# A change to a kernel

A Trainium2 kernel in raw Bass. Each change is traced through the code before it is run; then its result is given, and at the end why.

## The inputs

From the reference program:

~~~python
D_MODEL = 1024
BATCH = 1
SEQ = 512
DEPTH = 2
DEC_BATCH = 8
DEC_SEQ = 8
PAST_LEN = 256
PAGE_SIZE = 128
N_META = 16
N_EVEN = (DEPTH + 1) // 2
N_ODD = DEPTH // 2
A_HEAD_DIM = 64
A_HEADS = (D_MODEL // 2) // A_HEAD_DIM
A_KV_HEADS = 2
IDX_HEADS = 4
IDX_DIM = 64
TOPK_MAX = 256
META_BONUS = 1e30
Q_BLOCK = 128
ROPE_THETA = 500000.0
ROPE_FRAC = 4
DN_DK = 128
DN_DV = 128
DN_HEADS = (D_MODEL // 2) // DN_DV
CONV_W = 4
HG_DK = 128
HG_HEADS = D_MODEL // HG_DK
HG_DV = D_MODEL // HG_HEADS
CHUNK = 64
D_FF = 4 * D_MODEL
A_Q_W = A_HEADS * A_HEAD_DIM
A_KV_W = A_KV_HEADS * A_HEAD_DIM
IDX_Q_W = IDX_HEADS * IDX_DIM
DN_QK_W = DN_HEADS * DN_DK
DN_V_W = DN_HEADS * DN_DV
CONV_DIM = 2 * DN_QK_W + DN_V_W
EVEN_SPLITS = (A_Q_W, A_KV_W, A_KV_W, IDX_Q_W, IDX_DIM, IDX_HEADS, CONV_DIM, DN_HEADS, DN_HEADS, DN_V_W)
EVEN_IN = A_Q_W + 2 * A_KV_W + IDX_Q_W + IDX_DIM + IDX_HEADS + CONV_DIM + 2 * DN_HEADS + DN_V_W
EVEN_OUT = A_Q_W + DN_V_W
HG_F = HG_HEADS * HG_DK
~~~

The reference program's inputs, by name, type and shape:

~~~text
x_prompt: float32 [1, 512, 1024]
x_sample: float32 [8, 8, 1024]
cache_k: float32 [1, 20, 128, 2, 64]
cache_v: float32 [1, 20, 128, 2, 64]
cache_ik: float32 [1, 20, 128, 64]
state_conv: float32 [1, 8, 3, 1536]
state_delta: float32 [1, 8, 4, 128, 128]
state_hgrn: float32 [1, 8, 8, 128, 128]
page_table: int32 [8, 2]
meta: float32 [16, 1024]
ln_mix: float32 [2, 1024]
ln_ffn: float32 [2, 1024]
ln_final: float32 [1024]
w_in_e: float32 [1, 1024, 3148]
w_out_e: float32 [1, 1024, 1024]
dn_conv: float32 [1, 4, 1536]
dn_a_log: float32 [1, 4]
dn_dt_bias: float32 [1, 4]
dn_norm: float32 [1, 128]
w_in_o: float32 [1, 1024, 4096]
w_out_o: float32 [1, 1024, 1024]
hg_lb: float32 [2, 1024]
hg_norm: float32 [1, 128]
w_up: float32 [2, 1024, 4096]
w_down: float32 [2, 4096, 1024]
~~~

## The kernel

This version passes the check below. Parts that the changes do not touch are left out, as marked.

~~~python
from contextlib import ExitStack
import numpy as np
import concourse.bass as bass
from concourse import mybir
F32 = mybir.dt.float32
F32R = mybir.dt.float32r
I32 = mybir.dt.int32
ALU = mybir.AluOpType
ACT = mybir.ActivationFunctionType
AX = mybir.AxisListType
P = 128
D = 1024
KT = D // P
NS, QS = 8, 8
SAMP = NS * QS
META = 16
HEAD = SAMP + META
SEQ = 512
T = HEAD + SEQ
HALF = T // 2
NT = 1 + SEQ // P
# ... lines 22 to 29 left out
HGH = 8
CONV_W = 4
NSEG = NS + 1
EPS = 1e-6
NEG = -3.0e38
K_PROMPT = SEQ // 4 - META
# ... lines 36 to 48 left out
HC = 64
def constant_table():
# ... lines 51 to 60 left out
    parts["rotT"] = rot.T
    pos = np.concatenate([PAST + np.tile(np.arange(QS), NS), np.arange(META + SEQ)]).astype(np.float32)
    inv = (np.float32(500000.0) ** (-np.arange(half, dtype=np.float32) / np.float32(half))).astype(np.float32)
    ang = (pos[None, :] * inv[:, None]).astype(np.float32).astype(np.float64)
    cos, sin = np.ones((P, T)), np.zeros((P, T))
# ... lines 66 to 70 left out
    seg = np.full(P, -1)
    seg[:SAMP] = np.arange(SAMP) // QS
    seg[SAMP:HEAD] = NS
    same = (seg[:, None] == seg[None, :]) & (seg[:, None] >= 0)
# ... lines 75 to 79 left out
    sm = np.zeros((P, NSEG))
    sm[np.arange(HEAD), seg[:HEAD]] = 1
    parts["seg"] = sm
# ... lines 83 to 99 left out
    keep = np.ones((P, T))
    keep[:, 0:SAMP:QS] = 0
    keep[:, SAMP] = 0
    keep[:, HEAD::HC] = 0
# ... lines 104 to 111 left out
def hybrid_step(nc, x, consts, keep, at, w, wsmall, vecs, stconv, sdelta, shgrn, kvpages, ptab,
                y, krows, vrows, ikrows, convo_p, convo_s, delta_p, delta_s, hgrn_p, hgrn_s):
    ctx = ExitStack()
    with ctx:
# ... lines 116 to 119 left out
        ps = ctx.enter_context(nc.psum_tensor("ps", [P, 8, 512], F32))
# ... lines 121 to 124 left out
        NSPLIT, NX = 2 * 2 * KT * P, KT * T
        x_lo, hid, _, wsp, x_hi = overlay(("x_lo", [P, KT, T], F32R), ("hid", [P, 2, GROUP, T], F32R),
                                          ("gap", [P, NARENA - NX - NSPLIT - 2 * GROUP * T], F32),
                                          ("wsp", [P, 2, 2, KT * P], F32R), ("x_hi", [P, KT, T], F32R))
        xn = sb("xn", [P, KT, T])
        arena = sb("arena", [P, NARENA])
        h = sb("h", [P, KT, T])
# ... lines 132 to 134 left out
        sq = sb("sq", [P, 2, T])
        rn = sb("rn", [P, T])
# ... lines 137 to 140 left out
        def C(name):
            a, n = at[name]
            return cst[:, a:a + n]
# ... lines 144 to 159 left out
        proj = region(0, 24, T)
        M = 24 * T
        NSCR = 6816
        ct2 = region(M + NSCR, 2, T)
# ... lines 164 to 166 left out
        def sg(name):
            if name not in S:
                S[name] = sem(name)
            return S[name]
# ... lines 171 to 200 left out
        def act_square(n, k):
# ... lines 202 to 210 left out
            nc.scalar.activation(sq[:, k % 2, :], h[:, k, :], ACT.Square).then_inc(sg("norm_sq"), 1)
        def add_squares(eng, n):
            for k in range(1, KT - 1):
                c = (KT - 2) * n + k
                eng.wait_ge(sg("norm_sq"), KT * n + k + 1)
                if k == 1:
                    if n:
                        eng.wait_ge(sg("x_f"), KT * n)
                    eng.tensor_tensor(rn[:, :], sq[:, 0, :], sq[:, 1, :], ALU.add).then_inc(sg("norm_add"), 1)
                else:
                    eng.wait_ge(sg("norm_add"), c - 1)
                    eng.tensor_tensor(rn[:, :], rn[:, :], sq[:, k % 2, :], ALU.add).then_inc(sg("norm_add"), 1)
        def act_norm(n):
            nc.scalar.wait_ge(sg("norm_mm"), n + 1)
            act_root(rn[:, :], ps[:, 6:8, 0:HALF], 1.0 / D, C("eps"), "norm_ln", "norm_rt")
# ... lines 226 to 233 left out
        def pe_norm(n):
# ... lines 235 to 237 left out
            for last, v in enumerate((rn[:, :], sq[:, 1, :])):
                if last:
                    nc.tensor.wait_ge(sg("norm_sq"), KT * (n + 1))
                for e in range(2):
                    mm = nc.tensor.matmul(ps[:, 6 + e, 0:HALF], C("ones"), v[:, e * HALF:(e + 1) * HALF],
                                          start=(not last), stop=bool(last))
            mm.then_inc(sg("norm_mm"), 1)
        def dve_norm(n, dst):
            nc.vector.wait_ge(sg("norm_rt"), n + 1)
            for k in range(KT + 1):
                if k < KT:
                    ins = nc.vector.scalar_tensor_tensor(out=dst[:, k, :], in0=h[:, k, :],
                                                         scalar=vec[:, V_LN + 8 * n + k:V_LN + 8 * n + k + 1],
                                                         in1=rn[:, :], op0=ALU.mult, op1=ALU.mult)
# ... lines 252 to 254 left out
        def act_x_hi(src, k, ready, n):
            nc.scalar.wait_ge(sg(ready), n)
            nc.scalar.activation(x_hi[:, k, :], src[:, k, :], ACT.Copy).then_inc(sg("x_hi"), 1)
# ... lines 258 to 265 left out
        def act_w_hi(base, per, i, j):
# ... lines 267 to 269 left out
            nc.scalar.activation(wsp[:, j % 2, 0, :], ring[:, j % SLOTS, :], ACT.Copy).then_inc(w_hi, 1)
# ... lines 271 to 346 left out
        def act_ffn(n, u0, more=True):
            def step(i, last, squares=False):
                for j in range(STEP):
                    if j < STEP - 2 or not last:
                        act_w_hi(u0, STEP, i, j + 2)
                    if j < GROUP:
                        nc.scalar.wait_ge(sg("hid_sq"), 4 * GROUP * n + GROUP * i + j + 1)
                        nc.scalar.activation(hid[:, 0, j, :], sq[:, j % 2, :], ACT.Copy).then_inc(sg("hid_hi"), 1)
# ... lines 355 to 388 left out
        xn0 = region(M, KT, T)
        wsm = region(M + KT * T, KT, SMALL)
        def G(n):
            return gates[:, n, :].rearrange("p (t h) -> p t h", t=NT)
        def bct(v):
            return v.rearrange("p (o h) -> p o h", o=1).to_broadcast([P, NT, 4])
# ... lines 395 to 408 left out
        def act_small():
# ... lines 410 to 416 left out
            nc.scalar.activation(G(G_B), G(G_B), ACT.Ln, bias=C("one")).then_inc(sg("gate_act"), 1)
        ROPED = list(range(IK0, 24))
        def pe_rope(n):
# ... lines 420 to 422 left out
            for e in range(2):
                mm = nc.tensor.matmul(ps[:, 4 + e, 0:HALF], C("rotT"), proj[:, ROPED[n], e * HALF:(e + 1) * HALF],
                                      start=True, stop=True)
            mm.then_inc(sg("rope_mm"), 1)
        def pool_rope():
            for n, m in enumerate(ROPED):
                nc.gpsimd.wait_ge(sg("rope_mm"), n + 1)
                nc.gpsimd.tensor_tensor(proj[:, m, :], proj[:, m, :], C("cos"), ALU.mult).then_inc(sg("rope_c"), 1)
        def dve_rope(n, link):
            m = ROPED[n]
            nc.vector.wait_ge(sg("rope_mm"), n + 1)
            link(nc.vector.tensor_tensor(pairs(sq[:, n % 2, :]), ps[:, 4:6, 0:HALF], pairs(C("sin")), ALU.mult),
# ... lines 435 to 457 left out
        def act_tap(m):
            nc.scalar.wait_ge(bank_free, CONV_AT + m + 3)
            nc.scalar.activation(ct2[:, m % 2, SAMP:T], proj[:, m, SAMP:T], ACT.Copy, scale=tap(m, 3))\
                .then_inc(sg("conv_t"), 1)
        def dve_conv(m, link):
            nc.vector.wait_ge(sg("conv_t"), m + 1)
            for j in (2, 1, 0):
                d = 3 - j
                link(nc.vector.scalar_tensor_tensor(out=ct2[:, m % 2, SAMP + d:T], in0=proj[:, m, SAMP:T - d],
                                                    scalar=tap(m, j), in1=ct2[:, m % 2, SAMP + d:T],
                                                    op0=ALU.mult, op1=ALU.add))
            link(nc.vector.tensor_copy(ctail[:, m, :], proj[:, m, T - 3:T]), "conv_p")
# ... lines 470 to 473 left out
        l2r = [rn[:, :], ct2[:, 0, :]]
        def act_l2_squares(pair):
# ... lines 476 to 478 left out
            for n in (2 * pair, 2 * pair + 1):
                if n >= 2:
                    nc.scalar.wait_ge(sg("l2_mm"), n - 1)
                nc.scalar.activation(sq[:, n % 2, :], proj[:, n, :], ACT.Square).then_inc(sg("l2_sq"), 1)
        def act_l2_roots(pair):
            for n in (2 * pair, 2 * pair + 1):
# ... lines 485 to 487 left out
                sc_, b = (float(P), C("eps128")) if n < 4 else (1.0, C("eps"))
                act_root(l2r[n % 2], ps[:, 4 + 2 * (n % 2):6 + 2 * (n % 2), 0:HALF], sc_, b, "l2_ln", "l2_rt")
        def pe_l2(pair):
            if pair == 0:
                nc.tensor.wait_ge(sg("idx_rel"), IDX_HEADS * (NT - 1))
            for n in (2 * pair, 2 * pair + 1):
# ... lines 494 to 496 left out
                for e in range(2):
                    mm = nc.tensor.matmul(ps[:, 4 + 2 * (n % 2) + e, 0:HALF], C("ones"),
# ... lines 499 to 509 left out
        at_s = [region(GD + 5120, 4, P)] + [in_xn(4 * T + 512 * e) for e in range(4)]
        st = region(16 * T, 4, NS * P)
# ... lines 512 to 514 left out
        XL = [region(M + 6144, 4, P), rn[:, 0:512].rearrange("p (h c) -> p h c", h=4)]
# ... lines 516 to 518 left out
        egl = sb("egl", [P, NT, 4, NSEG])
# ... lines 520 to 525 left out
        def nseg(t):
            return NSEG if t == 0 else 1
        def pe_gdn_prep():
# ... lines 529 to 531 left out
            for t in range(NT):
# ... lines 533 to 537 left out
                nc.tensor.matmul(ps[0:R, 4, 0:4], C("cum" + v)[0:R, 0:R], g, start=True, stop=True)
                nc.tensor.matmul(ps[0:R, 4, 4:8], C("rest" + v)[0:R, 0:R], g, start=True, stop=True)
                ends = C("seg")[0:R, :] if t == 0 else C("one")[0:R, :]
                for hd in range(DNH):
                    mm = nc.tensor.matmul(ps[:, 4, 16 + NSEG * hd:16 + NSEG * hd + nseg(t)],
                                          g[:, hd:hd + 1].to_broadcast([R, P]), ends, start=True, stop=True)
# ... lines 544 to 547 left out
                for hd in range(DNH):
                    mm = nc.tensor.matmul(bank(5, P, R)[:, hd], g[:, hd:hd + 1].to_broadcast([R, P]),
                                          C("cum" + v)[0:R, 0:R], start=True, stop=True)
# ... lines 551 to 555 left out
                for hd in range(DNH):
                    nc.tensor.matmul(bank(6, R, R)[:, hd], kT(hd, t), qT(hd, t), start=True, stop=True)
                    nc.tensor.matmul(bank(7, R, R)[:, hd], kT(hd, t), kT(hd, t), start=True, stop=True)
                    mm = nc.tensor.transpose(bank(0, R)[:, hd], kT(hd, t), C("ident"))
                mm.then_inc(sg("gd_c"), 1)
        def dve_gdn_prep(link):
            nc.vector.wait_ge(sg("conv_out"), 32)
            for t in range(NT):
# ... lines 564 to 567 left out
                for hd in range(DNH):
                    ins = nc.vector.scalar_tensor_tensor(out=dec[e][0:R, hd, 0:R], in0=bank(5, R, R)[:, hd],
                                                         scalar=gcol[0:R, t, hd:hd + 1],
                                                         in1=C("decm" + v)[0:R, 0:R], op0=ALU.subtract, op1=ALU.add)
# ... lines 572 to 586 left out
        def act_gdn_prep():
            for t in range(NT):
# ... lines 589 to 591 left out
                nc.scalar.activation(egl[:, t, :, 0:nseg(t)],
                                     ps[:, 4, 16:16 + 4 * NSEG].rearrange("p (h s) -> p h s", h=4)[:, :, 0:nseg(t)],
# ... lines 594 to 600 left out
                for hd in range(DNH):
                    ins = nc.scalar.activation(kd[t][0:R, hd, :], bank(0, R)[:, hd], ACT.Copy,
# ... lines 603 to 606 left out
        def pool_inv():
            for n, (l, t) in enumerate(INV):
# ... lines 609 to 615 left out
                m = C(f"lev{l}")[0:R, 0:R].rearrange("p (o c) -> p o c", o=1).to_broadcast([R, 4, R])
                nc.gpsimd.tensor_tensor(XL[n % 2][0:R, :, 0:R], X[t][0:R, :, 0:R], m, ALU.mult)\
                    .then_inc(sg("inv_xl"), 1)
        def pe_inv():
            nc.tensor.wait_ge(sg("l2_rt"), 8)
            nc.tensor.wait_ge(sg("gd_kd"), NT)
            for n in range(len(INV) + 1):
                if n < len(INV):
# ... lines 624 to 634 left out
                    else:
                        if n >= 2:
                            nc.tensor.wait_ge(sg("inv_used"), n - 1)
                        for hd in range(DNH):
                            mm = nc.tensor.transpose(bank(2 + 2 * (n % 2), R, R)[:, hd], XL[n % 2][0:R, hd, 0:R],
                                                     C("ident")[0:R, 0:R])
# ... lines 641 to 655 left out
        def act_inv():
            nc.scalar.wait_ge(sg("gd_qk"), NT)
            for n, (l, t) in enumerate(INV):
                R = ROWS[t]
                if l:
# ... lines 661 to 663 left out
                    nc.scalar.activation(P1[n % 2][0:R, :, 0:R], bank(n % 2, R, R), ACT.Copy)\
                        .then_inc(sg("inv_p1"), 1)
        def dve_inv(link):
            for n, (l, t) in enumerate(INV):
                R = ROWS[t]
                nc.vector.wait_ge(sg("inv_2"), n + 1)
                if l == 0:
                    i4 = C("ident")[0:R, 0:R].rearrange("p (o c) -> p o c", o=1).to_broadcast([R, 4, R])
# ... lines 672 to 688 left out
        vmask = region(M, NSEG, P)
        oT = region(M + 2560, 4, T)
        def pe_gdn_scan():
# ... lines 692 to 702 left out
            for hd in range(DNH):
                mm = nc.tensor.transpose(bank(1, HEAD)[:, hd], rT[:, hd, 0:HEAD], C("ident"))
            mm.then_inc(sg("sc_r"), 1)
            for t in range(NT):
                R = ROWS[t]
                if t:
                    for hd in range(DNH):
                        nc.tensor.matmul(bank(1, R)[:, hd], proj[:, 8 + hd, COL0[t]:COL0[t] + R], C("ident"),
# ... lines 711 to 744 left out
        def pool_gdn_scan():
            nc.gpsimd.wait_ge(sg("sc_vn"), 1)
            for hd in range(DNH):
                if hd:
                    nc.gpsimd.wait_ge(sg("sc_kvm"), hd)
                nc.gpsimd.tensor_tensor(vmask[0:HEAD], vnew[0:HEAD, hd:hd + 1, :].to_broadcast([HEAD, NSEG, P]),
                                        C("seg")[0:HEAD, :].rearrange("p (s o) -> p s o", o=1)
                                        .to_broadcast([HEAD, NSEG, P]), ALU.mult).then_inc(sg("sc_vm"), 1)
        def act_gdn_scan():
            for t in range(NT):
                R = ROWS[t]
                nc.scalar.wait_ge(sg("sc_r"), t + 1)
                nc.scalar.activation(rbuf[0:R], bank(1, R), ACT.Copy).then_inc(sg("sc_rb"), 1)
# ... lines 758 to 762 left out
                for hd in range(DNH):
                    ins = nc.scalar.activation(vnew[0:R, hd, :], bank(2, R)[:, hd], ACT.Copy,
# ... lines 765 to 797 left out
        def gate_norm(eng, nh, o, z, nv, tag, base_bank):
            if eng == "act":
                for n in range(nh):
# ... lines 801 to 804 left out
                    nc.scalar.activation(sq[:, n % 2, :], o["v"](n), ACT.Square).then_inc(sg(tag + "_sq"), 1)
# ... lines 806 to 808 left out
                    act_root(rn[:, :], ps[:, base_bank:base_bank + 2, 0:HALF], 1.0 / P, C("eps"), tag + "_ln",
# ... lines 810 to 814 left out
            if eng == "pe":
                for n in range(nh):
# ... lines 817 to 819 left out
                    for e in range(2):
                        mm = nc.tensor.matmul(ps[:, base_bank + e, 0:HALF], C("ones"),
# ... lines 822 to 824 left out
            for n in range(nh):
                nc.vector.wait_ge(sg(tag + "_rt"), n + 1)
                dlink(nc.vector.scalar_tensor_tensor(out=o["v"](n), in0=o["v"](n), scalar=vec[:, nv:nv + 1],
                                                     in1=rn[:, :], op0=ALU.mult, op1=ALU.mult), tag + "_x")
# ... lines 829 to 911 left out
        def dve_choose(i, link):
# ... lines 913 to 915 left out
            hide = C("causal") if t else C("newb")[v]
# ... lines 917 to 932 left out
            link(nc.vector.tensor_tensor_scan(c_, C("one")[v].to_broadcast([R, W - a]), e_, 0.0,
# ... lines 934 to 939 left out
            if t:
# ... lines 941 to 945 left out
                link(nc.vector.tensor_tensor(d, d, C("causal"), ALU.min), "chosen")
            else:
# ... lines 948 to 951 left out
                link(nc.vector.tensor_tensor(d, d, C("newb")[v], ALU.min), "chosen")
        def pe_expand(a):
# ... lines 954 to 957 left out
            nc.tensor.matmul(ps[:, 7, 0:PAST + HEAD], C("expand")[0:SAMP, P * a:P * (a + 1)], sbias[0:SAMP, :],
# ... lines 959 to 965 left out
        pT = [xflat[:, 4 * T + 640 * e:4 * T + 640 * (e + 1)].rearrange("p (u c) -> p u c", u=5) for e in range(2)]
        on = xflat[:, 4 * T + 1280:4 * T + 1792]
# ... lines 968 to 1016 left out
        def pe_turn(n):
# ... lines 1018 to 1022 left out
            for u, (K, c) in enumerate(key_tiles(it)):
                tb, tc = turned(it, u)
                mm = nc.tensor.transpose(ps[0:K, tb, tc:tc + P], lm[n % 2][:, c:c + K], C("ident"))
# ... lines 1026 to 1058 left out
        def pe_o_turn(n):
# ... lines 1060 to 1067 left out
            if ITEMS[n][0] == "p":
                for u in range(4):
                    mm = nc.tensor.transpose(ps[:, 7, P * u:P * (u + 1)], on[:, P * u:P * (u + 1)], C("ident"))
            else:
                mm = nc.tensor.transpose(ps[0:HD, 7, 0:P], on[:, 0:HD], C("ident"))
# ... lines 1073 to 1092 left out
        def dve_attention(link, choice):
            for n in range(len(ITEMS) + 2):
# ... lines 1095 to 1103 left out
                if n < len(ITEMS):
                    it = ITEMS[n]
                    W = width(it)
                    b = bias[it[1]] if it[0] == "p" else ebias[:, it[2], :] if it[0] == "s" else C("metab")
# ... lines 1108 to 1132 left out
                if n - 2 in DONE:
# ... lines 1134 to 1138 left out
                    if it[0] == "p":
                        rs = rsum[:, it[1] % 2, :]
                        link(nc.vector.reciprocal(rs, rs))
                        link(nc.vector.tensor_tensor(on.rearrange("p (h c) -> p h c", h=8),
                                                     ps[:, 6, :].rearrange("p (h c) -> p h c", h=8),
                                                     rs.rearrange("p (h o) -> p h o", o=1)
                                                     .to_broadcast([P, 8, HD]), ALU.mult), "o_ev")
# ... lines 1146 to 1149 left out
        def act_attention():
            for n in range(len(ITEMS) + 2):
# ... lines 1152 to 1163 left out
                if 1 <= n <= len(ITEMS):
# ... lines 1165 to 1171 left out
                    else:
                        u, N = (1, min(it[1], 3)) if it[0] == "p" else (0, 2)
                        nc.scalar.activation(pT[m % 2][:, u:u + N, :].rearrange("p u c -> p (u c)"),
                                             ps[:, 4, 0:P * N], ACT.Copy).then_inc(sg("pr_ev_a"), 1)
                if n - 1 in SAMPLE_AT:
                    act_scores(NT - 1, [SAMPLE_AT.index(n - 1)])
                if n - 2 in DONE:
                    it, d = ITEMS[n - 2], DONE.index(n - 2)
                    nc.scalar.wait_ge(sg("o_tr"), d + 1)
                    if it[0] == "p":
                        nc.scalar.activation(xn[:, 0:4, COL0[it[1]]:COL0[it[1]] + P],
                                             ps[:, 7, :].rearrange("p (u c) -> p u c", u=4), ACT.Copy)\
                            .then_inc(sg("mix_a"), 1)
                        continue
                    for e in range(2):
# ... lines 1187 to 1194 left out
                        ins = nc.scalar.activation(dst, src, ACT.Copy)
# ... lines 1196 to 1210 left out
        def act_even():
            for u in range(U_EVEN):
# ... lines 1213 to 1215 left out
                act_evacuate(Units.even, 0, u, proj[:, m, :], ACT.Copy)
# ... lines 1217 to 1222 left out
                if u == CONV_AT + 12:
                    nc.scalar.preload_act_table_set("natural_log_exp_and_others")
# ... lines 1225 to 1262 left out
        v5 = region(M, NT, HGH * P)
        kkall = region(M + NT * HGH * P, HGH, T)
        EARLY = (B - M - NT * HGH * P) // T
        HB = M + NT * HGH * P + HGH * T
        at5 = [region(HB + NT * P * e, NT, P) for e in range(2)]
        kd5 = region(HB + 2 * NT * P, NT, P)
        hsp = region(HB + 3 * NT * P, SEQ // HC, P)
        HC0 = HB + 3 * NT * P + SEQ // HC * P
        hmask = region(HC0, NSEG, P)
        hst = [region(HC0 + NSEG * P + NS * P * e, NS, P) for e in range(2)]
        qe = region(HC0 + NSEG * P + 2 * NS * P, T)
        xt = [xn[:, k, :] for k in range(KT)]
        cb, dd, ee, kdT = (xt[0], xt[1]), (xt[2], xt[3]), (xt[4], xt[5]), (xt[6], xt[7])
        xe = [sq[:, 0, :], sq[:, 1, :]]
        hp_fin = spb[:, 0:HGH * P].rearrange("p (h c) -> p h c", h=HGH)
        oT5 = region(0, HGH, T)
        ecl = sb("ecl", [P, 2, NSEG + SEQ // HC])
        FROM = [0, 0, 0, SAMP, HEAD, HEAD]
        def v_bank(a, t):
            return (NT * a + t) % 8
        def pe_values5():
            for j in range(VUNITS):
                a, q = j // 4, j % 4
                nc.tensor.wait_ge(w_lo, Units.values + j + 1)
                nc.tensor.wait_ge(bank_free, Units.values + 2)
                wh, wl = wsp[:, j % 2, 0, :], wsp[:, j % 2, 1, :]
                for t in range(NT):
                    if a and q == 0 and v_bank(a, t) < NT:
                        nc.tensor.wait_ge(sg("v_out"), v_bank(a, t) + 1)
                    c = slice(COL0[t], COL0[t] + ROWS[t])
                    for k in range(2):
                        for x, w_ in ((x_hi, wh), (x_hi, wl), (x_lo, wh)):
                            mm = nc.tensor.matmul(ps[0:ROWS[t], v_bank(a, t), :], x[:, 2 * q + k, c],
                                                  w_[:, 512 * k:512 * (k + 1)],
                                                  start=(q == 0 and k == 0 and x is x_hi and w_ is wh),
                                                  stop=(q == 3 and k == 1 and x is x_lo))
                mm.then_inc(w_used, 1)
        def act_values5():
            for j in range(VUNITS):
                if j < VUNITS - 2:
                    act_w_hi(Units.values, VUNITS, 0, j + 2)
                if j < EARLY:
                    nc.scalar.wait_ge(bank_free, Units.values + 2)
                    act_sigmoids(j)
                a, q = j // 4, j % 4
                if q == 3:
                    nc.scalar.wait_ge(w_used, Units.values + j + 1)
                    for t in range(NT):
                        nc.scalar.activation(v5[0:ROWS[t], t, 512 * a:512 * (a + 1)], ps[0:ROWS[t], v_bank(a, t), :],
                                             ACT.Copy).then_inc(sg("v_out"), 1)
        def lower_bounds():
            dlink(nc.vector.tensor_tensor(lbv[:, 0, :], vec[:, V_LB1:V_LB1 + 8], vec[:, V_LB0:V_LB0 + 8],
                                          ALU.subtract))
            dlink(nc.vector.tensor_scalar(lbv[:, 1, :], lbv[:, 0, :], -1.0, None, ALU.mult), "lb_diff")
        def blocks(v, l):
            b = 1 << l
            return v[:, FROM[l]:T].rearrange("p (n o b) -> p n o b", o=2, b=b)
        NL = HLEVELS + 1
        def ends(v):
            out = []
            for a, n, c in ((0, NS, QS), (SAMP, 1, META), (HEAD, SEQ // HC, HC)):
                w_ = v[:, a:a + n * c].rearrange("p (n c) -> p n c", c=c)
                out.append((w_, w_[:, :, c - 1:c]))
            return out
        PERIODS = range(HGH + 2)
        def dec_no(hd, l):
            return NL * hd + 1 + l
        def act_hgrn():
            nc.scalar.wait_ge(sg("lb_diff"), 1)
            nc.scalar.wait_ge(sg("v_out"), 2 * NT)
            nc.scalar.activation(lbv[:, :, :], lbv[:, :, :], ACT.Sigmoid).then_inc(sg("lb"), 1)
            for hd in range(EARLY, HGH):
                act_sigmoids(hd)
            nc.scalar.preload_act_table_set("natural_log_exp_and_others")
            act_front_ln(0)
            act_decay(dec_no(0, -1), 0)
            act_decay(dec_no(0, 0), 0)
            for hd in PERIODS:
                for l in range(NL):
                    if hd < HGH and l < HLEVELS - 1:
# ... lines 1343 to 1348 stand in the diff
                        nc.scalar.wait_ge(sg("go_mm"), hd - 1)
                        act_root(rn[:, :], ps[:, 6:8, 0:HALF], 1.0 / P, C("eps"), "go_ln", "go_rt")
                    if l == 2 and hd + 1 < HGH:
                        act_front_ln(hd + 1)
                    if l == 5 and hd < HGH:
                        if hd:
                            nc.scalar.wait_ge(sg("hg_done"), hd)
                        nc.scalar.activation(qe, cb[hd % 2], ACT.Exp).then_inc(sg("hg_qe"), 1)
        def act_sigmoids(hd):
            nc.scalar.activation(kkall[:, hd], proj[:, hd, :], ACT.Sigmoid, scale=-1.0).then_inc(sg("hg_sig"), 1)
            nc.scalar.activation(proj[:, hd, :], proj[:, hd, :], ACT.Sigmoid).then_inc(sg("hg_sig"), 1)
        def act_front_ln(hd):
            nc.scalar.wait_ge(sg("hg_f"), hd + 1)
            nc.scalar.activation(proj[:, hd, :], proj[:, hd, :], ACT.Ln).then_inc(sg("hg_ln"), 1)
        def act_decay(i, a):
            nc.scalar.wait_ge(sg("hg_dif"), i + 1)
            if i >= 2:
                nc.scalar.wait_ge(sg("hg_mul"), i - 1)
            nc.scalar.activation(ee[i % 2][:, a:T], dd[i % 2][:, a:T], ACT.Exp).then_inc(sg("hg_exp"), 1)
        def act_hgrn_post(hd, l):
            if l == 0:
                nc.scalar.wait_ge(sg("hg_kt"), hd + 1)
                if hd:
                    nc.scalar.wait_ge(sg("hp_kv"), hd)
                nc.scalar.activation(kd5[:, 1:NT, :], ps[:, 4, :].rearrange("p (t c) -> p t c", t=4), ACT.Copy)
                nc.scalar.activation(kd5[0:HEAD, 0, :], ps[0:HEAD, 5, 0:P], ACT.Copy).then_inc(sg("hg_kdt"), 1)
# ... lines 1375 to 1389 stand in the diff
            pool_dif_end(0)
            for hd in range(HGH):
                for l in range(HLEVELS):
                    i = dec_no(hd, l)
                    nc.gpsimd.wait_ge(sg("hg_exp"), i - 1)
                    b = 1 << l
                    c_, d_ = blocks(cb[hd % 2], l), blocks(dd[i % 2], l)
                    mid = c_[:, :, 0, b - 1:b].to_broadcast([P, c_.shape[1], b])
# ... lines 1398 to 1412 stand in the diff
            if i >= 2:
                nc.gpsimd.wait_ge(sg("hg_exp"), i - 1)
            for (w_, l_), (o_, _) in zip(ends(cb[hd % 2]), ends(dd[i % 2])):
                ins = nc.gpsimd.tensor_tensor(o_, l_.to_broadcast(list(w_.shape)), w_, ALU.subtract)
            ins.then_inc(sg("hg_dif"), 1)
        def dve_front_f(hd):
            nc.vector.wait_ge(sg("hg_sig"), 2 * hd + 2)
            nc.vector.tensor_scalar(kkall[:, hd], kkall[:, hd], lbv[:, 1, hd:hd + 1], None, ALU.mult)
            nc.vector.tensor_scalar(proj[:, hd, :], proj[:, hd, :], lbv[:, 1, hd:hd + 1], lbv[:, 0, hd:hd + 1],
                                    ALU.mult, ALU.add).then_inc(sg("hg_f"), 1)
        def dve_front_scan(hd):
            nc.vector.wait_ge(sg("hg_ln"), hd + 1)
            if hd >= 2:
                nc.vector.wait_ge(sg("hg_qe"), hd - 1)
                nc.vector.wait_ge(sg("hg_dif"), NL * (hd - 1))
            nc.vector.tensor_tensor_scan(cb[hd % 2], C("sin"), proj[:, hd, :], 0.0, ALU.mult, ALU.add)\
                .then_inc(sg("hg_cb"), 1)
        def dve_front_kd(hd):
            i = dec_no(hd, -1)
            nc.vector.wait_ge(sg("hg_exp"), i + 1)
            nc.vector.wait_ge(sg("hg_f"), hd + 1)
            if hd >= 2:
                nc.vector.wait_ge(sg("hg_kt"), hd - 1)
            nc.vector.tensor_tensor(kdT[hd % 2], kkall[:, hd], ee[i % 2], ALU.mult).then_inc(sg("hg_mul"), 1)
        def dve_level(hd, l):
            n, i = NL * hd + l, dec_no(hd, l)
            nc.vector.wait_ge(sg("hg_exp"), i + 1)
            if n >= 2:
                nc.vector.wait_ge(sg("hg_g"), xe_reader(hd, l))
            e_, x_ = blocks(ee[i % 2], l), blocks(xe[l % 2], l)
            nc.vector.tensor_tensor(x_[:, :, 0, :], blocks(kkall[:, hd], l)[:, :, 0, :], e_[:, :, 0, :], ALU.mult)
            nc.vector.tensor_tensor(x_[:, :, 1, :], blocks(proj[:, 8 + hd, :], l)[:, :, 1, :], e_[:, :, 1, :],
                                    ALU.mult).then_inc(sg("hg_mul"), 1)
        def dve_hgrn(link):
            nc.vector.wait_ge(sg("hg_zero"), 2)
            nc.vector.wait_ge(sg("lb"), 1)
            nc.vector.wait_ge(sg("keep_in"), 16)
            nc.vector.wait_ge(sg("state_out"), 32)
            dve_front_f(0)
            dve_front_scan(0)
            dve_front_kd(0)
            dve_level(0, 0)
            for hd in PERIODS:
                for l in range(NL):
                    if hd < HGH and l < HLEVELS - 1:
                        dve_level(hd, l + 1)
                    if hd + 1 < HGH and l == HLEVELS - 1:
                        dve_front_kd(hd + 1)
                    if hd + 1 < HGH and l == HLEVELS:
                        dve_level(hd + 1, 0)
                    p_, g_ = hd - 1, hd - 2
                    post = 0 <= p_ < HGH
                    if l == 3 and post:
                        nc.vector.wait_ge(sg("hs_m"), p_ + 1)
                        if hd < HGH:
                            nc.vector.wait_ge(sg("hg_g"), NL * hd + 3)
                        link(nc.vector.tensor_copy(hsp[:, 0, :], ps[:, meta_bank(p_), P:2 * P]), "hs_m0")
                    if l == 0 and post:
                        take(p_, HLEVELS)
                        nc.vector.wait_ge(sg("hg_qe"), p_ + 1)
                        q = proj[:, 8 + p_, :]
                        nc.vector.tensor_tensor(q, q, qe, ALU.mult)
                        a = 0
                        for _, l_ in ends(qe):
                            n = l_.shape[1]
                            ins = nc.vector.tensor_copy(ecl[:, p_ % 2, a:a + n].rearrange("p (n o) -> p n o", o=1), l_)
                            a += n
                        link(ins, "hg_done")
                    if l and hd < HGH:
                        take(hd, l - 1)
                    if l == 1 and hd + 1 < HGH:
                        dve_front_f(hd + 1)
                    if l == 3 and hd + 1 < HGH:
                        dve_front_scan(hd + 1)
                    if l == 2 and 0 <= g_:
                        o = oT5[:, g_, :]
                        nc.vector.wait_ge(sg("go_rt"), g_ + 1)
                        link(nc.vector.scalar_tensor_tensor(out=o, in0=o, scalar=vec[:, V_HGN:V_HGN + 1],
                                                            in1=rn[:, :], op0=ALU.mult, op1=ALU.mult), "go_x")
                        nc.vector.tensor_tensor(o, o, proj[:, 16 + g_, :], ALU.mult).then_inc(sg("go_out"), 1)
                    if l == 3 and post:
                        nc.vector.wait_ge(sg("hs_kv"), p_ + 1)
# ... lines 1495 to 1500 left out
                    if l == 5 and post:
                        nc.vector.wait_ge(sg("hp_kv"), p_ + 1)
                        for c in range(SEQ // HC):
                            dst = hsp[:, c + 1, :] if c + 1 < SEQ // HC else hp_fin[:, p_, :]
                            link(nc.vector.scalar_tensor_tensor(
                                out=dst, in0=hsp[:, c, :], scalar=ecl[:, p_ % 2, NSEG + c:NSEG + c + 1],
# ... lines 1507 to 1509 left out
        def take(hd, l):
            n = NL * hd + l
            m = C("ident" if l == HLEVELS else f"lev{l}").bitcast(I32)
            nc.vector.wait_ge(sg("hg_g"), n + 1)
            if hd >= 2 and l == 0:
                nc.vector.wait_ge(sg("hp_o"), hd - 1)
            b = 2 * (n % 2)
            a_ = at5[hd % 2]
            ins = nc.vector.copy_predicated(a_[:, 1:NT, :], m.rearrange("p (o c) -> p o c", o=1)
                                            .to_broadcast([P, 4, P]),
# ... lines 1520 to 1547 left out
        def pe_hgrn():
            for hd in PERIODS:
                for l in range(NL):
                    p_ = hd - 1
                    post = 0 <= p_ < HGH
                    if l == 2 and post:
                        nc.tensor.wait_ge(sg("hg_kdt"), p_ + 1)
                        nc.tensor.wait_ge(sg("hs_vm"), p_ + 1)
                        nc.tensor.wait_ge(sg("hg_take"), min(NL * hd + 1, NL * HGH))
                        nc.tensor.matmul(ps[:, meta_bank(p_), P:2 * P], kd5[0:HEAD, 0, :], hmask[0:HEAD, NS, :],
# ... lines 1558 to 1560 left out
                    if l == 0 and 0 <= hd - 2:
                        nc.tensor.wait_ge(sg("go_sq"), hd - 1)
                        nc.tensor.wait_ge(sg("hp_s"), SEQ // HC * (hd - 1))
                        for e in range(2):
                            mm = nc.tensor.matmul(ps[:, 6 + e, 0:HALF], C("ones"), rn[:, e * HALF:(e + 1) * HALF],
# ... lines 1566 to 1569 left out
        def pe_hgrn_post(hd, l):
            vh = slice(P * hd, P * (hd + 1))
            if l == 0:
                if hd:
                    nc.tensor.wait_ge(sg("hp_ob"), hd)
                    nc.tensor.wait_ge(sg("hs_ob"), hd)
                for t in range(NT):
                    c = slice(COL0[t], COL0[t] + ROWS[t])
                    o = ps[0:HEAD, 5, 0:P] if t == 0 else ps[:, 4, P * (t - 1):P * t]
                    mm = nc.tensor.transpose(o, kdT[hd % 2][:, c], C("ident"))
                mm.then_inc(sg("hg_kt"), 1)
            if l == 1:
# ... lines 1582 to 1588 left out
                nc.tensor.matmul(ps[:, 5, 0:HEAD], v5[0:HEAD, 0, vh], at5[hd % 2][0:HEAD, 0, 0:HEAD],
                                 start=False, stop=True, skip_group_check=True).then_inc(sg("hs_o"), 1)
            if l == 2:
                if hd:
                    nc.tensor.wait_ge(sg("go_ln"), hd)
                for b in range(2):
                    mm = nc.tensor.matmul(ps[:, 6 + b, :], kd5[0:HEAD, 0, :],
                                          hmask[0:HEAD, 4 * b:4 * b + 4, :].rearrange("p s c -> p (s c)"),
                                          start=True, stop=True)
                mm.then_inc(sg("hs_kv"), 1)
            if l == 4:
                nc.tensor.wait_ge(sg("hs_s"), hd + 1)
                for c in range(SEQ // HC):
                    t, r = 1 + c // 2, slice(HC * (c % 2), HC * (c % 2) + HC)
                    mm = nc.tensor.matmul(ps[:, 6 + c % 2, P * (c // 2):P * (c // 2 + 1)], kd5[r, t, :], v5[r, t, vh],
                                          start=True, stop=True)
                mm.then_inc(sg("hp_kv"), 1)
            if l == 6:
                nc.tensor.wait_ge(sg("hs_ob"), hd + 1)
                nc.tensor.wait_ge(sg("hp_s"), SEQ // HC * (hd + 1) - 1)
                for c in range(SEQ // HC):
                    t, r = 1 + c // 2, slice(HC * (c % 2), HC * (c % 2) + HC)
                    o = ps[:, 4 + c % 2, HC * (c // 2):HC * (c // 2 + 1)]
                    nc.tensor.matmul(o, v5[r, t, vh], at5[hd % 2][r, t, r], start=True, stop=False)
                    mm = nc.tensor.matmul(o, hsp[:, c, :], proj[:, 8 + hd, HEAD + HC * c:HEAD + HC * (c + 1)],
                                          start=False, stop=True)
                mm.then_inc(sg("hp_o"), 1)
        def sp_hgrn_states(sp):
# ... lines 1617 to 1621 left out
                if hd < HGH:
                    if hd >= 2:
                        sp.wait_ge(sg("hs_out" + str(hd % 2)), 16 * (hd // 2))
                    sp.dma_start(hst[hd % 2], shgrn[:, hd]).then_inc(sg("hs_in" + str(hd % 2)), 16)
            sp.wait_ge(sg("hp_s"), SEQ // HC * HGH)
            sp.dma_start(hgrn_p, hp_fin).then_inc(sg("hp_out"), 16)
        def sp_weights(sp, a, b):
            with sp.Fori(0, b - a) as i:
                for s in range(SLOTS):
                    sp.wait_ge(w_lo, SLOTS * i + (SLOTS * a + s + 1))
                    sp.dma_start(ring[:, s, :], w[SLOTS * i + (SLOTS * (a + 1) + s)]).then_inc(w_in[s], 16)
        block = ctx.enter_context(nc.Block())
        @block.sync
        def _(sp):
            for i in range(XIN):
                c = slice(KT // XIN * i, KT // XIN * (i + 1))
                sp.dma_start(h[:, c, :], x[:, c, :]).then_inc(sg(f"x_in{i}"), 16)
            for s in range(SLOTS):
                sp.dma_start(ring[:, s, :], w[s]).then_inc(w_in[s], 16)
            sp_weights(sp, 0, U_EVEN // SLOTS)
            sp.wait_ge(sg("pt_in"), 16)
            sp.wait_ge(w_used, U_EVEN)
            for s in range(NS):
                for g in range(NPG):
                    pg = sp.value_load(pt_sb[0:1, NPG * s + g:NPG * s + g + 1], min_val=0, max_val=NPOOL - 1)
                    sp.dma_start(pages[:, s, g], kvpages[pg]).then_inc(sg("pages_in"), 16)
            sp_weights(sp, U_EVEN // SLOTS, Units.out_o // SLOTS)
            sp_hgrn_states(sp)
            sp_weights(sp, Units.out_o // SLOTS, UNITS // SLOTS - 1)
            sp.wait_ge(sg("x_f"), 5 * KT)
            sp.dma_start(y, xn[:, :, :]).then_inc(sg("y_out"), 16)
            sp.wait_ge(sg("y_out"), 16)
            sp.wait_ge(sg("hs_out0"), 16 * (HGH // 2))
            sp.wait_ge(sg("hs_out1"), 16 * (HGH // 2))
            sp.wait_ge(sg("hp_out"), 16)
        @block.gpsimd
        def _(pool):
            pool.dma_start(pt_sb[:, :], ptab).then_inc(sg("pt_in"), 16)
            pool.dma_start(hist[:, :, :, 0:CONV_W - 1], stconv).then_inc(sg("hist_in"), 16)
            pool_rope()
            pool_conv()
            pool.wait_ge(sg("roped"), len(ROPED))
            pool.dma_start(C("sin"), keep).then_inc(sg("keep_in"), 16)
            pool.dma_start(krows, proj[:, AK0, :]).then_inc(sg("rows_out"), 16)
            pool.dma_start(ikrows, proj[0:HD, IK0, :]).then_inc(sg("rows_out"), 16)
            pool.dma_start(vrows, tokm[:, :, 0:P]).then_inc(sg("rows_out"), 16)
            pool.wait_ge(sg("conv_p"), 12)
            pool.dma_start(convo_p, ctail[:, :, :]).then_inc(sg("conv_out"), 16)
            pool.dma_start(convo_s, hist).then_inc(sg("conv_out"), 16)
            pool_sample_queries()
            pool.wait_ge(sg("conv_out"), 32)
            pool.wait_ge(sg("l2_done"), 8)
            pool.wait_ge(sg("mix_a"), len(DONE))
            pool.wait_ge(sg("rows_out"), 48)
            pool.dma_start(st, sdelta).then_inc(sg("st_in"), 16)
            pool_inv()
            pool_gdn_scan()
            pool.wait_ge(sg("sc_kv0"), DNH)
            pool.wait_ge(sg("sc_s"), NT)
            pool.dma_start(delta_s, st).then_inc(sg("state_out"), 16)
            pool.dma_start(delta_p, sp_st[:, NT % 2]).then_inc(sg("state_out"), 16)
            add_squares(nc.gpsimd, 1)
            add_squares(nc.gpsimd, 2)
            pool.wait_ge(sg("v_out"), 2 * NT)
            pool_hgrn()
            add_squares(nc.gpsimd, 3)
            add_squares(nc.gpsimd, 4)
        @block.scalar
        def _(act):
            act.dma_start(cst[:, :], consts).then_inc(const_in, 16)
            act.dma_start(vec[:, :], vecs).then_inc(const_in, 16)
            act.dma_start(wsm, wsmall).then_inc(small_in, 16)
            act.wait_ge(const_in, 32)
            for k in range(KT):
                act_square(0, k)
            act_w_hi(0, GROUP, 0, 0)
            act_w_hi(0, GROUP, 0, 1)
            act_norm(0)
            act_even()
            act_attention()
# ... lines 1702 to 1707 stand in the diff
            act_w_hi(Units.out_e, GROUP, 0, 0)
            act_w_hi(Units.out_e, GROUP, 0, 1)
            for k in range(4):
                act_x_hi(xn, k, "mix_a", len(DONE))
            gate_norm("act", DNH, O_E, z_e, V_DN, "ge", 6)
            act_out(Units.out_e, 1)
            act_norm(1)
            act_ffn(0, Units.ffn0)
            act_norm(2)
            act.wait_ge(sg("state_out"), 32)
            act_dense(1, Units.odd, proj, ACT.Copy)
            act_dense(2, Units.odd + 8, region(8 * T, 16, T), ACT.Silu)
            act_values5()
            act_hgrn()
            act.wait_ge(sg("go_mm"), HGH)
            act_w_hi(Units.out_o, GROUP, 0, 0)
            act_w_hi(Units.out_o, GROUP, 0, 1)
            act.wait_ge(sg("hs_out0"), 16 * (HGH // 2))
            act.wait_ge(sg("hs_out1"), 16 * (HGH // 2))
            for k in range(KT):
                act_x_hi(oT5, k, "go_out", k + 1)
            act_out(Units.out_o, 3)
            act_norm(3)
            act_ffn(1, Units.ffn1, more=False)
            act_norm(4)
        @block.vector
        def _(dve):
            dve.wait_ge(const_in, 32)
            dlink(nc.vector.memset(mx[:, :], 0.0), "bank_free")
            dlink(nc.vector.memset(mx[:, :], 0.0), "bank_free")
            add_squares(nc.vector, 0)
            dve_w_lo(0, GROUP, 0, 0)
            dve_w_lo(0, GROUP, 0, 1)
            dve_norm(0, xn0)
            choice = dve_even(dlink)
            dve_attention(dlink, choice)
            dve_gdn_prep(dlink)
            dve_inv(dlink)
            dve_gdn_scan(dlink)
            dve_w_lo(Units.out_e, GROUP, 0, 0)
            dve_w_lo(Units.out_e, GROUP, 0, 1)
            for k in range(4):
                dve_x_lo(xn, k)
            gate_norm("dve", DNH, O_E, z_e, V_DN, "ge", 6)
            dve_out(Units.out_e)
            dve_norm(1, xn)
            dve_ffn(0, Units.ffn0)
            dve_norm(2, xn)
            dve_w_los(3, Units.odd)
            for j in range(VUNITS - 2):
                dve_w_lo(Units.values, VUNITS, 0, j + 2)
            lower_bounds()
            dve.wait_ge(sg("v_out"), 2 * NT)
            dve_hgrn(dlink)
            dve_w_lo(Units.out_o, GROUP, 0, 0)
            dve_w_lo(Units.out_o, GROUP, 0, 1)
            for k in range(KT):
                dve_x_lo(oT5, k)
            dve_out(Units.out_o)
            dve_norm(3, xn)
            dve_ffn(1, Units.ffn1, more=False)
            dve_norm(4, xn)
        @block.tensor
        def _(pe):
            pe.wait_ge(const_in, 32)
            pe_norm(0)
            pe_even()
            pe_attention()
            pe_gdn_prep()
            pe_inv()
            pe_gdn_scan()
            gate_norm("pe", DNH, O_E, z_e, V_DN, "ge", 6)
            pe_dense(1, Units.out_e, 1)
            pe_norm(1)
            pe_ffn(0, Units.ffn0)
            pe_norm(2)
            pe_dense(3, Units.odd, 3)
            pe_values5()
            pe.wait_ge(sg("v_out"), 2 * NT)
            pe_hgrn()
# ... lines 1788 to 1808 left out
def kernel(x_prompt, x_sample, cache_k, cache_v, cache_ik, state_conv, state_delta, state_hgrn, page_table,
# ... lines 1810 to 1816 left out
    def cols(v):
        return A(v).reshape(-1, P).T
# ... lines 1819 to 1847 left out
    outs = {
        "y": (P, KT, T), "krows": (P, T), "vrows": (P, NT, P), "ikrows": (HD, T), "convo_p": (P, 12, 3),
# ... lines 1850 to 1863 left out
    y = o["y"].transpose(2, 1, 0).reshape(T, D)
    kr, ikr = o["krows"].T, o["ikrows"].T
    vr = np.concatenate([o["vrows"][0:HEAD, 0]] + [o["vrows"][:, t] for t in range(1, NT)])
    cs = o["convo_s"][:, :, :, 8:11].transpose(2, 3, 1, 0).reshape(1, NS, 3, 12 * P)
    return (
        y[None, HEAD:], y[:SAMP].reshape(NS, QS, D),
        kr[SAMP:].reshape(1, 1, META + SEQ, KVH, HD), vr[SAMP:].reshape(1, 1, META + SEQ, KVH, HD),
        ikr[SAMP:].reshape(1, 1, META + SEQ, HD),
# ... lines 1872 to 1879 left out
~~~

## The check

Each version is built for the chip and then run in the instruction-level simulator with its race detector on. The run must end, and the outputs must be finite and agree with the reference within bounds. A version can fail by a data race, a semaphore race, a deadlock, NaN or inf, wrong values, a read of memory that it has not written, or a refusal by the build. The simulator fills memory that was never written with NaN and refuses most reads of bytes that still belong to an earlier tile.

## Change 1, to the kernel above

~~~diff
--- before.py
+++ after.py
@@ -1343,6 +1343,8 @@
                         act_decay(dec_no(hd, l + 1), FROM[l + 1])
                     if hd + 1 < HGH and l >= HLEVELS - 1:
                         act_decay(dec_no(hd + 1, l - HLEVELS), 0)
+                    if l == 0 and 0 <= hd - 2:
+                        act_hgrn_out(hd - 2)
                     if 0 <= hd - 1 < HGH:
                         act_hgrn_post(hd - 1, l)
                     if l == 1 and 0 <= hd - 2:
@@ -1375,15 +1377,15 @@
             if l == 2:
                 nc.scalar.wait_ge(sg("hs_o"), hd + 1)
                 nc.scalar.activation(oT5[:, hd, 0:HEAD], ps[:, 5, 0:HEAD], ACT.Copy).then_inc(sg("hs_ob"), 1)
-            if l == 6:
-                nc.scalar.wait_ge(sg("hp_o"), hd + 1)
-                nc.scalar.activation(oT5[:, hd, HEAD:T].rearrange("p (n o c) -> p o n c", o=2, c=HC),
-                                     ps[:, 4:6, 0:SEQ // 2].rearrange("p o (n c) -> p o n c", c=HC), ACT.Copy)\
-                    .then_inc(sg("hp_ob"), 1)
-                nc.scalar.wait_ge(sg("hp_ob"), hd + 1)
-                if hd:
-                    nc.scalar.wait_ge(sg("go_x"), hd)
-                nc.scalar.activation(rn[:, :], oT5[:, hd, :], ACT.Square).then_inc(sg("go_sq"), 1)
+        def act_hgrn_out(hd):
+            nc.scalar.wait_ge(sg("hp_o"), hd + 1)
+            nc.scalar.activation(oT5[:, hd, HEAD:T].rearrange("p (n o c) -> p o n c", o=2, c=HC),
+                                 ps[:, 4:6, 0:SEQ // 2].rearrange("p o (n c) -> p o n c", c=HC), ACT.Copy)\
+                .then_inc(sg("hp_ob"), 1)
+            nc.scalar.wait_ge(sg("hp_ob"), hd + 1)
+            if hd:
+                nc.scalar.wait_ge(sg("go_x"), hd)
+            nc.scalar.activation(rn[:, :], oT5[:, hd, :], ACT.Square).then_inc(sg("go_sq"), 1)
         def pool_hgrn():
             for e in range(2):
                 nc.gpsimd.memset(at5[e], 0.0).then_inc(sg("hg_zero"), 1)
@@ -1398,15 +1400,14 @@
                     nc.gpsimd.tensor_tensor(d_[:, :, 0, :], mid, c_[:, :, 0, :], ALU.subtract)
                     nc.gpsimd.tensor_tensor(d_[:, :, 1, :], c_[:, :, 1, :], mid, ALU.subtract)\
                         .then_inc(sg("hg_dif"), 1)
-                    if l == 4:
-                        if hd:
-                            nc.gpsimd.wait_ge(sg("hs_kv"), hd)
-                        nc.gpsimd.tensor_tensor(hmask[0:HEAD], v5[0:HEAD, 0:1, P * hd:P * (hd + 1)]
-                                                .to_broadcast([HEAD, NSEG, P]),
-                                                C("seg")[0:HEAD, :].rearrange("p (s o) -> p s o", o=1)
-                                                .to_broadcast([HEAD, NSEG, P]), ALU.mult).then_inc(sg("hs_vm"), 1)
                 if hd + 1 < HGH:
                     pool_dif_end(hd + 1)
+                    if hd:
+                        nc.gpsimd.wait_ge(sg("hs_kv"), hd)
+                    nc.gpsimd.tensor_tensor(hmask[0:HEAD], v5[0:HEAD, 0:1, P * hd:P * (hd + 1)]
+                                            .to_broadcast([HEAD, NSEG, P]),
+                                            C("seg")[0:HEAD, :].rearrange("p (s o) -> p s o", o=1)
+                                            .to_broadcast([HEAD, NSEG, P]), ALU.mult).then_inc(sg("hs_vm"), 1)
         def pool_dif_end(hd):
             i = dec_no(hd, -1)
             nc.gpsimd.wait_ge(sg("hg_cb"), hd + 1)
@@ -1702,6 +1703,7 @@
             act_gdn_prep()
             act_inv()
             nc.scalar.activation(proj[:, Z0:Z0 + 4, :], proj[:, Z0:Z0 + 4, :], ACT.Silu).then_inc(sg("z_gate"), 1)
+            nc.scalar.preload_act_table_set("natural_log_exp_and_others")
             act_gdn_scan()
             act.wait_ge(sg("sc_ob"), NT)
             act.wait_ge(sg("conv_out"), 32)
~~~

### Trace

1. The hunks, in the diff's order.
   - `act_hgrn`: calls `act_hgrn_out(hd - 2)` at `l == 0` when `hd >= 2`. It touches PSUM banks 4 and 5, `oT5`, `rn`, and `hp_o`, `hp_ob`, `go_x`, `go_sq`.
   - `act_hgrn_post`: its `l == 6` branch becomes the body of `act_hgrn_out`, with the same two activations and three waits.
   - `pool_hgrn`: the `hmask` product leaves the `l == 4` branch of the level loop and goes after `pool_dif_end(hd + 1)`. It touches `hmask`, `v5`, `hs_kv`, `hs_vm`.
   - The scalar block: adds `preload_act_table_set("natural_log_exp_and_others")` after the z `Silu`, before `act_gdn_scan()`.

2. Constants. `PERIODS = range(HGH + 2)` gives periods 0 to 9 with `HGH = 8`. `act_hgrn_post(p)` runs in period p + 1, so its old `l == 6` part for head 7 ran in period 8. The new call runs head g in period g + 2, so head 0 in period 2, head 3 in period 5, head 7 in period 9. All eight heads are covered once.

3. Does the later evacuation of banks 4 and 5 let TensorE overwrite them? `pe_hgrn_post(p, 0)` runs in period p + 1 and first does `nc.tensor.wait_ge(sg("hp_ob"), hd)`. For p = 1 this is period 2 and needs `hp_ob` at 1, which `act_hgrn_out(0)` gives in period 2. The overwrite therefore comes after the read. ScalarE places that call before `act_hgrn_post(1, 0)`, which waits for `hg_kt` at 2 and so for those transposes. Its position is what avoids a cycle: ScalarE frees the banks, then waits for the transposes.

4. Can `act_hgrn_out(g)` itself wait in a ring? It waits for `hp_o` at g + 1, raised by `pe_hgrn_post(g, 6)` in period g + 1. It then waits for `go_x` at g, which VectorE raises at `l == 2` of period g + 1 for head g - 1. For g = 3 in period 5: `hp_o` 4 comes from period 4 and `go_x` 3 from period 4, `l == 2`. Both precede period 5. VectorE's path to them needs `go_rt` 3, from ScalarE in period 4 at `l == 1`. No ring appears here.

5. Is `rn` safe? The Square writes `rn` at `l == 0` of period g + 2. TensorE reads it after `go_sq` at `hd - 1` = g + 1. ScalarE then waits `go_mm` at g + 1 before `act_root` overwrites it, and VectorE reads it after `go_rt`. The next Square waits for `go_x` at g + 1. The read of `oT5` after the Copy on the same engine has the retained `hp_ob` wait at g + 1. The sample columns were written in period g + 1 at `l == 2`, and their increment is awaited by `nc.tensor.wait_ge(sg("hs_ob"), hd + 1)` before `hp_o`, which the Square is behind.

6. Do banks 6 and 7 still keep order? TensorE writes the norm sum at period g + 2, `l == 0`, after `hp_s` at 8(g + 1), thus after the state reads of head g. The next writer of them is `pe_hgrn_post(g + 1, 2)`, which waits for `go_ln` at g + 1, given at `l == 1` of the same period. ScalarE reaches that without needing the `hs_kv` that this writer raises. This closes.

7. The moved `hmask` product: which block holds it? The lines stand as

   `if hd + 1 < HGH:`
   `    pool_dif_end(hd + 1)`
   `    if hd:`
   `        nc.gpsimd.wait_ge(sg("hs_kv"), hd)`
   `    nc.gpsimd.tensor_tensor(hmask[0:HEAD], ...).then_inc(sg("hs_vm"), 1)`

   The product has the indentation of `pool_dif_end(hd + 1)`, so it runs only under `hd + 1 < 8`.

8. Run by hand. At hd = 0: `pool_dif_end(1)` waits for `hg_cb` 2, raised by `dve_front_scan(1)` at period 0, `l == 3`. Then the product is made and `hs_vm` = 1. TensorE needs it only in period 1 at `l == 2`. At hd = 3: `pool_dif_end(4)`, wait `hs_kv` 3, which `pe_hgrn_post(2, 2)` raises in period 3; then `hs_vm` = 4. The meta matmul reading `hmask[0:HEAD, NS, :]` is issued before the matmul that raises `hs_kv`, and matmuls complete in program order, so that reader is covered too. At hd = 6: `hs_vm` = 7. At hd = 7: `8 < 8` is false, nothing runs, and `hs_vm` stays at 7.

9. Who waits for 8? `pe_hgrn` in period 8, `l == 2`, has p_ = 7 and `post = 0 <= 7 < 8` true. It executes `nc.tensor.wait_ge(sg("hs_vm"), p_ + 1)`, that is 8. Before the change the product ran at `l == 4` for every hd from 0 to 7, giving 8. No other printed line increments `hs_vm`, and the whole body of `pool_hgrn` is visible across kernel and diff.

10. What follows the block? TensorE never issues the meta matmul of head 7. VectorE at period 8, `l == 3`, waits for `hs_m` at 8. ScalarE cannot get `hp_o` 8 for `act_hgrn_out(7)` in period 9. GpSimd leaves `pool_hgrn` and waits in `add_squares(nc.gpsimd, 3)` on `norm_sq`, which depends on later ScalarE work. The sync queue waits for `hp_s` at 64. Nobody can raise `hs_vm`.

11. The preload: `act_gdn_scan` starts with Copy activations, and copy is a filler present in every set according to the Trainium skill's ScalarE activation LUT page. The preload follows the Silu on the same queue, and it affects timing only. The remaining functions in the left-out lines cannot be checked here.

12. Weighing. The moved output evacuation is held by `hp_ob`, `go_x` and `go_mm`. The missing eighth `hs_vm` increment is certain on every schedule, and no race was found before it. The forecast is that the run stops with TensorE waiting for `hs_vm` at 8 in period 8.

Verdict before the run: it deadlocks (chance of passing: 2 in 100).

### Result

The version deadlocked.

~~~text
DeadlockException: Deadlock detected!
simulate(): machine quiescent with 7 timeline(s) still parked — deadlock:
  The program has branches, so an instruction said to be still to come may never run.
  Core 0: PE is stuck at I-11610 (EventSemaphore, just before kernel.py:1558): hs_vm (Sem160) is 7 and must be >= 8. Everything found on this core that adds to it has run; PL I-1023 (TensorTensor, kernel.py:1407) is the last in program order.
  Core 0: ACT is stuck at I-2761 (Activation, kernel.py:1382): hp_o (Sem219) is 7 and must be >= 8. PE I-11641 (Matmult, kernel.py:1614) would add 1, but comes 28 instructions after I-11610, where PE is stuck.
  Core 0: SP is stuck at I-410 (DMACopy, kernel.py:1622): hs_s (Sem123) is 7 and must be >= 8. DVE I-5623 (TensorScalarPtr, kernel.py:1498) would add 1, but comes 9 instructions after I-5613, where DVE is stuck.
  Core 0: DVE is stuck at I-5613 (TensorCopy, kernel.py:1470): hs_m (Sem246) is 7 and must be >= 8. PE I-11611 (Matmult, kernel.py:1558) would add 1, but comes 1 instruction after I-11610, where PE is stuck.
  Core 0: PL is stuck at I-1043 (EventSemaphore, just before kernel.py:219): norm_sq (Sem154) is 24 and must be >= 26. ACT I-2798 (Activation, kernel.py:211) would add 1, but comes 20 instructions after I-2761, where ACT is stuck; 15 more instructions would add to it.
~~~

## Trying a fix

Steps 7 to 9 found this fault: PE waits for `hs_vm` 8, the count is 7, and PL I-1023 is the last adder. The product must leave `if hd + 1 < HGH:` yet stay after `pool_dif_end`, so head 7 gets its `hmask` and the intended later placement survives.

~~~diff
--- before.py
+++ after.py
@@ -1403,10 +1403,10 @@
                 if hd + 1 < HGH:
                     pool_dif_end(hd + 1)
-                    if hd:
-                        nc.gpsimd.wait_ge(sg("hs_kv"), hd)
-                    nc.gpsimd.tensor_tensor(hmask[0:HEAD], v5[0:HEAD, 0:1, P * hd:P * (hd + 1)]
-                                            .to_broadcast([HEAD, NSEG, P]),
-                                            C("seg")[0:HEAD, :].rearrange("p (s o) -> p s o", o=1)
-                                            .to_broadcast([HEAD, NSEG, P]), ALU.mult).then_inc(sg("hs_vm"), 1)
+                if hd:
+                    nc.gpsimd.wait_ge(sg("hs_kv"), hd)
+                nc.gpsimd.tensor_tensor(hmask[0:HEAD], v5[0:HEAD, 0:1, P * hd:P * (hd + 1)]
+                                        .to_broadcast([HEAD, NSEG, P]),
+                                        C("seg")[0:HEAD, :].rearrange("p (s o) -> p s o", o=1)
+                                        .to_broadcast([HEAD, NSEG, P]), ALU.mult).then_inc(sg("hs_vm"), 1)
         def pool_dif_end(hd):
             i = dec_no(hd, -1)
~~~

The product now runs for `hd` 0 to 7, so `hs_vm` reaches 8. For head 7 it waits only for `hs_kv` 7, which TensorE raises in period 7 without needing that product, so no ring forms. Untested remain `act_hgrn_out(7)` in period 9 and the hand-over of PSUM to `out_o`, where left-out waits matter. The `go_sq`, `go_mm` and `go_x` counts come to 8 each, so a second fault looks unlikely. Chance of passing: 91 in 100.

The patched version passed the check.

The run confirms that the patched version ends and agrees with the reference; it was not run on a chip. The patch cures the fault by supplying head 7's `hmask`, and keeps the later placement, the moved evacuation and the preload; neither of the last two was tested alone. The forecast's count of 8 for `go_mm` rests on the left-out line that raises it. No other printed place shows the same slip.

## Why change 1 failed

A wait for more than the total of all increments never ends; the rule comes from the code and the message. Before the change the product stood in the level loop, which runs for every head with no guard for a next one. The Trainium skill's page on debugging hangs names unsatisfiable semaphore waits as a cause of kernel hangs, so a chip would hang too (not run).

The trace in hindsight. The forecast of a deadlock was right, by the real cause. Steps 7 to 9 decided it.

One statement is false, in step 10: "The sync queue waits for `hp_s` at 64". SP stops earlier, at `hs_s`; its deciding lines are partly left out. The same step's `hs_m`, `hp_o` and `norm_sq` waits match the message.

Step 6 names the "next writer" of banks 6 and 7 without the unprinted `meta_bank`, and step 8 places the `hs_kv` matmul after the meta matmul across left-out lines. The patched version keeps the moved evacuation and the preload, so the check accepts them together.

To carry over. When a block that raises a semaphore is moved under another guard, such as one for "the next head", count its runs over all trips, the first and the last included, and compare the total with the largest value any engine waits for.
